# A change to a kernel

A Trainium2 kernel in Tile. Each change is traced through the code before it is run; then its result is given, and at the end why.

## The inputs

From the reference program:

~~~python
D_MODEL = 1024
BATCH = 1
SEQ = 512
DEPTH = 1
RET_HEADS = 8
RET_DK = 64
RET_DV = 128
DN_HEADS = 8
DN_DK = 128
DN_DV = 128
CHUNK = 128
SHORT_CONV = 4
FFN_CONV = 3
D_FF = 2816
ROPE_BASE = 10000.0
EPS = 1e-6
GN_EPS = 1e-5
RET_QK = RET_HEADS * RET_DK
RET_V = RET_HEADS * RET_DV
DN_QK = DN_HEADS * DN_DK
DN_V = DN_HEADS * DN_DV
SPLITS = (RET_QK, RET_QK, RET_V, RET_V, DN_QK, DN_QK, DN_V, DN_V, DN_HEADS, DN_HEADS, D_MODEL, D_MODEL)
D_IN = sum(SPLITS)
DN_CONV_CH = 2 * DN_QK + DN_V
kernel_name = "retention_gated_deltanet_convffn_hybrid"
_drawn_inputs = setup_inputs
def setup_inputs(seed: int = 0) -> dict:
    key = jax.random.key(seed)
    ks = jax.random.split(key, 20)
    f32 = jnp.float32
    nrm = lambda k, shape, s: jax.random.normal(k, shape, f32) * s
    dt = jnp.exp(jax.random.uniform(ks[6], (DEPTH, DN_HEADS), f32, np.log(1e-3), np.log(1e-1)))
    return {
        "x": jax.random.normal(ks[0], (BATCH, SEQ, D_MODEL), f32),
        "g_mix": 1.0 + nrm(ks[1], (DEPTH, D_MODEL), 0.05),
        "w_in": nrm(ks[2], (DEPTH, D_MODEL, D_IN), D_MODEL ** -0.5),
        "ret_norm_g": 1.0 + nrm(ks[3], (DEPTH, RET_V), 0.05),
        "dn_conv_w": nrm(ks[4], (DEPTH, SHORT_CONV, DN_CONV_CH), SHORT_CONV ** -0.5),
        "dn_a_log": jnp.log(jax.random.uniform(ks[5], (DEPTH, DN_HEADS), f32, 1.0, 16.0)),
        "dn_dt_bias": dt + jnp.log(-jnp.expm1(-dt)),
        "dn_norm_g": 1.0 + nrm(ks[7], (DEPTH, DN_DV), 0.05),
        "w_ret_br": nrm(ks[8], (DEPTH, RET_V, D_MODEL), RET_V ** -0.5),
        "w_dn_br": nrm(ks[9], (DEPTH, DN_V, D_MODEL), DN_V ** -0.5),
        "w_o": nrm(ks[10], (DEPTH, D_MODEL, D_MODEL), D_MODEL ** -0.5),
        "g_ffn": 1.0 + nrm(ks[11], (DEPTH, D_MODEL), 0.05),
        "w_up": nrm(ks[12], (DEPTH, D_MODEL, 2 * D_FF), D_MODEL ** -0.5),
        "ffn_conv_w": nrm(ks[13], (DEPTH, FFN_CONV, 2 * D_FF), FFN_CONV ** -0.5),
        "ffn_conv_b": nrm(ks[14], (DEPTH, 2 * D_FF), 0.01),
        "w_down": nrm(ks[15], (DEPTH, D_FF, D_MODEL), D_FF ** -0.5),
        "g_final": 1.0 + nrm(ks[16], (D_MODEL,), 0.05),
    }
def setup_inputs(seed=0):
    import zlib
    import numpy as np
    out = dict(_drawn_inputs(seed))
    spreads = {}
    factors = {'ret_norm_g': 3.634, 'dn_norm_g': 3.374, 'ffn_conv_b': 8.0}
    for name, (base, spread) in spreads.items():
        noise = np.random.default_rng([zlib.crc32(name.encode()), seed]).standard_normal(out[name].shape)
        drawn = base * np.exp(spread * noise) if base else spread * noise
        out[name] = __import__('jax').numpy.asarray(drawn.astype(out[name].dtype))
    for name, factor in factors.items():
        out[name] = (out[name] * factor).astype(out[name].dtype)
    return out
~~~

## The kernel

This version passes the check below.

~~~python
from contextlib import ExitStack
import numpy as np
import concourse.bacc as bacc
import concourse.bass as bass
import concourse.tile as tile
from concourse import bass_utils, mybir
F32 = mybir.dt.float32
F32R = mybir.dt.float32r
AF = mybir.ActivationFunctionType
ALU = mybir.AluOpType
PSUM = bass.MemoryType.PSUM
DRAM = bass.MemoryType.DRAM
P = 128
T = 512
D = 1024
NT = T // P
KT = D // P
H = 8
RDK = 64
DFF = 2816
NF = DFF // P
EPS = 1e-6
GN_EPS = 1e-5
DK_SCALE = 128 ** -0.5
RQ, RK, RV, RG, DQ, DK_, DV_, DZ, DB, GR, GD = (
    0, 512, 1024, 2048, 3072, 4096, 5120, 6144, 7168, 7184, 8208)
P_CW, P_RG, P_DG, P_FW, P_FB, P_BA, P_N = 0, 96, 104, 105, 237, 281, 409
C_ID, C_U, C_QD, C_VD, C_GC, C_RC, C_RS, C_N = 0, 128, 256, 768, 776, 780, 1036, 1292
def weight_blocks():
    b = []
    for h in range(H):
        b += [("c", "w_in", o + h * P) for o in (DK_, DQ, DV_)]
    for o in (RQ, RK, RV, RV + 512):
        b += [("r", "w_in", 2 * i, o) for i in range(4)]
    b += [("c", "w_in", DZ + c * P) for c in range(8)]
    b += [("c", "w_in", RG + c * P) for c in range(8)]
    for c in range(8):
        b += [("c", "w_in", GD + c * P), ("c", "w_in", GR + c * P),
              ("c", "w_dn_br", c * P), ("c", "w_ret_br", c * P)]
    for o in (0, 512):
        b += [("r", "w_o", 2 * i, o) for i in range(4)]
    for j in range(NF):
        b += [("c", "w_up", j * P), ("c", "w_up", DFF + j * P)]
    for o in (0, 512):
        b += [("r", "w_down", 2 * i, o) for i in range(NF // 2)]
    return b
BLOCKS = weight_blocks()
def body(nc, tc, ctx, io):
    vec, act, pe, pool, sp = nc.vector, nc.scalar, nc.tensor, nc.gpsimd, nc.sync
    const = ctx.enter_context(tc.tile_pool(name="const", bufs=1))
    heap = ctx.enter_context(tc.tile_pool(name="heap", bufs=1))
    wp = ctx.enter_context(tc.tile_pool(name="wp", bufs=1))
    mini = ctx.enter_context(tc.tile_pool(name="mini", bufs=1))
    psp = ctx.enter_context(tc.tile_pool(name="psp", bufs=8, space=PSUM))
    dram = ctx.enter_context(tc.tile_pool(name="dram", bufs=1, space=DRAM))
    mix = ExitStack()
    small = mix.enter_context(tc.tile_pool(name="small", bufs=1))
    late = []
    HEAP, HEAP2, RAWB, WB = 56, 20, 3, 4
    def S(name, dt=F32):
        return heap.tile([P, T], dt, name=name, tag="s", bufs=HEAP)
    def S2(name, dt=F32):
        return late[0].tile([P, T], dt, name=name, tag="s2", bufs=HEAP2)
    def s4(name, n=4, bufs=16):
        return mini.tile([P, n], F32, name=name, tag=f"n{n}", bufs=bufs)
    def PS(name):
        return psp.tile([P, T], F32, name=name, tag="ps")
    def v3(ap, n=4):
        return ap.rearrange("p (n f) -> p n f", n=n)
    def bc(ap, f=P):
        return ap.unsqueeze(2).to_broadcast([ap.shape[0], ap.shape[1], f])
    def ck(n, f=P):
        return slice(n * f, (n + 1) * f)
    clock = [0.0]
    tasks = []
    def spawn(gen, after=0.0):
        tasks.append([clock[0] + after, gen])
    def poll():
        for task in list(tasks):
            if task[0] <= clock[0]:
                try:
                    d = next(task[1])
                    task[0] = max(task[0], clock[0] - 1.0) + d
                except StopIteration:
                    tasks.remove(task)
    def passed(us):
        clock[0] += us
    def hold(cond):
        n = 0
        while not cond():
            passed(0.2)
            poll()
            n += 1
            assert n < 100000
    ready = {}
    traced = [0]
    def ensure(upto):
        while traced[0] <= min(upto, len(BLOCKS) - 1):
            i = traced[0]
            traced[0] += 1
            with tc.high_priority():
                raw = wp.tile([P, D], F32, name="wraw", tag="wraw", bufs=RAWB)
                sp.dma_start(raw, io["w"][i])
                hi = wp.tile([P, D], F32R, name="whi", tag="whi", bufs=WB)
                act.copy(hi, raw)
                lo = wp.tile([P, D], F32R, name="wlo", tag="wlo", bufs=WB)
                vec.tensor_tensor(lo, raw, hi.bitcast(F32), ALU.subtract)
            ready[i] = (hi, lo)
    cursor = [0]
    def take(kind):
        i = cursor[0]
        cursor[0] += 1
        assert BLOCKS[i][0] == kind
        ensure(i + WB)
        hi, lo = ready.pop(i)
        n = 8 if kind == "c" else 2
        return v3(hi, n), v3(lo, n)
    def mm3(ps, whi, wlo, xhi, xlo, start, stop):
        pe.matmul(ps, whi, xhi, start=start, stop=False)
        pe.matmul(ps, whi, xlo, start=False, stop=False)
        pe.matmul(ps, wlo, xhi, start=False, stop=stop)
    def dense_c(x, name):
        whi, wlo = take("c")
        ps = PS(name)
        for k in range(KT):
            mm3(ps, whi[:, k], wlo[:, k], x[0][k], x[1][k], k == 0, k == KT - 1)
            passed(0.65)
            poll()
        return ps
    def dense_r(pss, x, k0=0, nb=4, last=KT, done=None):
        for i in range(nb):
            whi, wlo = take("r")
            for t in range(NT):
                for kk in range(2):
                    k = k0 + 2 * i + kk
                    mm3(pss[t], x[0][k][:, ck(t)], x[1][k][:, ck(t)], whi[:, kk], wlo[:, kk],
                        k == 0, k == last - 1)
                    passed(0.65)
                if done and i == nb - 1:
                    spawn(done(t))
                poll()
    cst = const.tile([P, 256], F32, name="cst")
    cst2 = small.tile([P, C_N - 256], F32, name="cst2")
    prm = const.tile([P, P_N], F32, name="prm")
    ident = cst[:, C_ID:C_ID + P]
    umask = cst[:, C_U:C_U + P]
    ones = const.tile([P, P], F32, name="ones")
    vec.memset(ones, 1.0)
    mhalf = const.tile([P, 4], F32, name="mhalf")
    vec.memset(mhalf, -0.5)
    def rsqrt(out, ms):
        pool.tensor_tensor(out, ms, mhalf[:, :out.shape[1]], ALU.pow)
    def load_rows(src, n, S=S):
        g = [S(f"{n}{i}") for i in range(2)]
        for i in range(2):
            sp.dma_start(g[i], src[ck(i, T)].partition_broadcast(P))
        return g
    def row_scale(ssq):
        r = s4("rs", 2)
        vec.scalar_tensor_tensor(r[:, :1], ssq[:, :1], EPS, ssq[:, 1:], ALU.add, ALU.add)
        rsqrt(r[:, 1:], r[:, :1])
        return r[:, 1:]
    def half_ssq(ssq, i, half, junk):
        act.activation(junk, half, AF.Square, scale=1.0 / 32.0, accum_out=ssq[:, i:i + 1])
    def scale_rows(halves, rr, g, xs):
        for i in range(2):
            vec.scalar_tensor_tensor(xs[i], halves[i], rr, g[i], ALU.mult, ALU.mult)
    def split(dst_hi, dst_lo, src):
        act.copy(dst_hi, src)
        vec.tensor_tensor(dst_lo, src, dst_hi.bitcast(F32), ALU.subtract)
    def transpose4(src, name):
        pt = PS(name)
        for n in range(NT):
            pe.transpose(pt[:, ck(n)], src[:, ck(n)], ident)
        passed(0.43)
        return pt
    xv = io["x"].rearrange("(t p) d -> t p d", p=P)
    x_in = [[S(f"x{t}{i}") for i in range(2)] for t in range(NT)]
    for t in range(NT):
        for i in range(2):
            sp.dma_start(x_in[t][i], xv[t, :, ck(i, T)])
        if t == 0:
            gmix = load_rows(io["g_mix"], "gmix")
            sp.dma_start(cst, io["cst"][:, :256])
    sp.dma_start(prm, io["prm"])
    xs_all = []
    for t in range(NT):
        xs = [S(f"xs{t}{i}") for i in range(2)]
        ssq = s4("ssqx", 2)
        for i in range(2):
            half_ssq(ssq, i, x_in[t][i], xs[i])
        scale_rows(x_in[t], row_scale(ssq), gmix, xs)
        xs_all.append(xs)
    ensure(0)
    alog = const.tile([P, H], F32, name="alog")
    sp.dma_start(alog, io["dn_a_log"].partition_broadcast(P))
    dtb = const.tile([P, H], F32, name="dtb")
    sp.dma_start(dtb, io["dn_dt_bias"].partition_broadcast(P))
    ensure(1)
    sp.dma_start(cst2, io["cst"][:, 256:])
    ba_r = v3(prm[:, P_BA:P_BA + P], 8)
    ba_hi = const.tile([P, 8, 16], F32R, name="ba_hi")
    ba_lo = const.tile([P, 8, 16], F32R, name="ba_lo")
    split(ba_hi, ba_lo, ba_r)
    uhi = [S(f"uhi{k}", F32R) for k in range(KT)]
    ulo = [S(f"ulo{k}", F32R) for k in range(KT)]
    u = (uhi, ulo)
    for hf in range(2):
        for k2 in range(KT // 2):
            pt = PS("pt")
            for kk in range(2):
                k = 2 * k2 + kk
                for t in range(2):
                    pe.transpose(pt[:, ck(2 * kk + t)], xs_all[2 * hf + t][k // 4][:, ck(k % 4)], ident)
            for kk in range(2):
                k = 2 * k2 + kk
                split(uhi[k][:, ck(hf, 256)], ulo[k][:, ck(hf, 256)], pt[:, ck(kk, 256)])
    def t48(name):
        return const.tile([P, NT, H], F32, name=name)
    def hn(name):
        return const.tile([P, H, NT], F32, name=name)
    def flat(a):
        return a.rearrange("p h n -> p (h n)")
    beta, G, eG, egl, ekd = hn("beta"), hn("G"), hn("eG"), hn("egl"), hn("ekd")
    g_dram = dram.tile([32, P], F32, name="g_dram")
    e_dram = dram.tile([32, P], F32, name="e_dram")
    have = set()
    def decays(pba):
        ba_c = const.tile([16, T], F32, name="ba_c")
        act.copy(ba_c, pba[:16])
        yield 0.9
        pbt = PS("pbt")
        for t in range(NT):
            pe.transpose(pbt[:, ck(t, 16)], ba_c[:, ck(t)], ident[:16, :16])
        ba = const.tile([P, NT, 16], F32, name="ba")
        e = const.tile([P, NT, 16], F32, name="e")
        ea = const.tile([P, H], F32, name="ea")
        act.activation(ea, alog, AF.Exp)
        vec.tensor_copy(ba, pbt[:, :64].rearrange("p (t c) -> p t c", c=16))
        vec.tensor_tensor(ba[:, :, 8:], ba[:, :, 8:], dtb.unsqueeze(1).to_broadcast([P, NT, H]), ALU.add)
        vec.scalar_tensor_tensor(e, ba, -1.0, ba, ALU.mult, ALU.min)
        act.activation(e, e, AF.Exp)
        z, z2, pl = t48("z"), t48("z2"), t48("pl")
        ec = e[:, :, 8:]
        vec.tensor_scalar(z, ec, 2.0, None, ALU.add)
        vec.reciprocal(z, z)
        vec.tensor_tensor(z, z, ec, ALU.mult)
        vec.tensor_tensor(z2, z, z, ALU.mult)
        vec.tensor_scalar(pl, z2, 2.0 / 17.0, 2.0 / 15.0, ALU.mult, ALU.add)
        for m in (13, 11, 9, 7, 5, 3, 1):
            vec.tensor_tensor(pl, pl, z2, ALU.mult)
            vec.tensor_scalar(pl, pl, 2.0 / m, None, ALU.add)
        vec.tensor_tensor(pl, pl, z, ALU.mult)
        vec.scalar_tensor_tensor(pl, ba[:, :, 8:], 0.0, pl, ALU.max, ALU.add)
        gneg = hn("gneg")
        vec.scalar_tensor_tensor(gneg.rearrange("p h n -> p n h"), pl, -1.0,
                                 ea.unsqueeze(1).to_broadcast([P, NT, H]), ALU.mult, ALU.mult)
        num, den = t48("num"), t48("den")
        vec.scalar_tensor_tensor(num, ba[:, :, :8], 0.0, e[:, :, :8], ALU.is_ge, ALU.max)
        vec.tensor_scalar(den, e[:, :, :8], 1.0, None, ALU.add)
        vec.reciprocal(den, den)
        vec.tensor_tensor(beta.rearrange("p h n -> p n h"), num, den, ALU.mult)
        yield 6.0
        pg = PS("pg")
        pe.matmul(pg[:, :32], umask, flat(gneg), start=True, stop=True)
        pe.matmul(pg[:, 32:64], ones, flat(gneg), start=True, stop=True)
        gl = hn("gl")
        vec.tensor_copy(flat(G), pg[:, :32])
        vec.tensor_copy(flat(gl), pg[:, 32:64])
        vec.tensor_tensor(ekd, gl, G, ALU.subtract)
        act.activation(eG, G, AF.Exp)
        act.activation(egl, gl, AF.Exp)
        act.activation(ekd, ekd, AF.Exp)
        yield 1.5
        pgt = PS("pgt")
        pe.transpose(pgt[:32, :P], flat(G), ident)
        pe.transpose(pgt[:32, P:2 * P], flat(eG), ident)
        gt = const.tile([32, 2 * P], F32, name="gt")
        vec.tensor_copy(gt, pgt[:32, :2 * P])
        sp.dma_start(g_dram, gt[:, :P])
        sp.dma_start(e_dram, gt[:, P:])
        have.add("G")
    em, egb = {}, {}
    def row_of(d, h):
        return d[4 * h:4 * h + 4, :].rearrange("n f -> (n f)").partition_broadcast(P)
    def decay_tiles(hs):
        while "G" not in have:
            yield 0.3
        for h in hs:
            gb = S(f"gb{h}")
            sp.dma_start(gb, row_of(g_dram, h))
            for n in range(NT):
                vec.tensor_scalar(gb[:, ck(n)], gb[:, ck(n)], G[:, h, n:n + 1], None, ALU.subtract)
            vec.scalar_tensor_tensor(gb, gb, -1.0, gb, ALU.mult, ALU.min)
            act.activation(gb, gb, AF.Exp)
            em[h] = gb
            yield 0.0
    def conv_silu(ps, ci, name):
        w = prm[:, P_CW + 4 * ci:P_CW + 4 * ci + 4]
        acc = S(name)
        act.activation(acc, ps, AF.Identity, scale=w[:, 3:4])
        for j in (2, 1, 0):
            s = 3 - j
            vec.scalar_tensor_tensor(acc[:, s:], ps[:, :T - s], w[:, j:j + 1], acc[:, s:], ALU.mult, ALU.add)
        act.activation(acc, acc, AF.Silu)
        return acc
    GH = 4
    NS = GH * NT
    NP = 4 * NS
    tts = [small.tile([P, NT, P], F32, name=f"tt{i}") for i in range(GH)]
    tas = [small.tile([P, NT, 64], F32, name=f"ta{i}") for i in range(GH)]
    for tl in tts + tas:
        pool.memset(tl, 0.0)
    a_dram = [dram.tile([4, GH, NT, 32, 32], F32, name=f"a_dram{g}") for g in range(2)]
    x_dram = [dram.tile([4, GH, NT, 32, 32], F32, name=f"x_dram{g}") for g in range(2)]
    R32 = [ck(b, 32) for b in range(4)]
    heads = [dict(h=h, got=set()) for h in range(H)]
    def k_front(hd, ps):
        h = hd["h"]
        kT = hd["kT"] = conv_silu(ps, 8 + h, f"k{h}")
        yield 5.0
        pkk = PS("pkk")
        for n in range(NT):
            pe.matmul(pkk[:, ck(n)], kT[:, ck(n)], kT[:, ck(n)], start=True, stop=True)
        passed(0.87)
        A = hd["A"] = S(f"A{h}")
        ssk = s4("ssk")
        for n in range(NT):
            vec.scalar_tensor_tensor(A[:, ck(n)], pkk[:, ck(n)], 1.0, ident, ALU.mult, ALU.mult,
                                     accum_out=ssk[:, n:n + 1])
        vec.tensor_scalar(ssk, ssk, EPS, None, ALU.add)
        rk = s4("rk")
        rsqrt(rk, ssk)
        while h not in em:
            yield 0.3
        c1, c2, s = (mini.tile([P, 4], F32, name=n, tag=n, bufs=10) for n in ("c1", "c2", "sr"))
        vec.tensor_tensor(c1, beta[:, h], rk, ALU.mult)
        vec.tensor_tensor(s, c1, rk, ALU.mult)
        vec.scalar_tensor_tensor(c2, s, -1.0, eG[:, h], ALU.mult, ALU.mult)
        for n in range(NT):
            vec.scalar_tensor_tensor(A[:, ck(n)], pkk[:, ck(n)], s[:, n:n + 1], em[h][:, ck(n)], ALU.mult, ALU.mult)
        pool.affine_select(v3(em[h]), v3(em[h]), [[0, NT], [1, P]], ALU.is_ge, 0.0, base=0, channel_multiplier=-1)
        hd["c1"], hd["c2"] = c1, c2
        for b in range(4):
            sp.dma_start(a_dram[h // GH][b, h % GH].rearrange("n i j -> i n j"), v3(A)[R32[b], :, R32[b]])
        hd["got"].add("k")
    def q_front(hd, ps):
        h = hd["h"]
        gb = S(f"egb{h}")
        sp.dma_start(gb, row_of(e_dram, h))
        qT = hd["qT"] = conv_silu(ps, h, f"q{h}")
        yield 5.0
        pqt = transpose4(qT, "pqt")
        ssq = s4("ssqq")
        junk = S("junk")
        for n in range(NT):
            act.activation(junk[:, ck(n)], pqt[:, ck(n)], AF.Square, accum_out=ssq[:, n:n + 1])
        vec.tensor_scalar(ssq, ssq, EPS, None, ALU.add)
        rq = s4("rq")
        rsqrt(rq, ssq)
        rqs = hd["rqs"] = mini.tile([P, 4], F32, name="rqs", tag="rqs", bufs=10)
        vec.tensor_scalar(rqs, rq, DK_SCALE, None, ALU.mult)
        while "k" not in hd["got"]:
            yield 0.3
        pqk = PS("pqk")
        for n in range(NT):
            pe.matmul(pqk[:, ck(n)], hd["kT"][:, ck(n)], qT[:, ck(n)], start=True, stop=True)
        passed(0.87)
        hd["attn"] = em.pop(h)
        vec.tensor_tensor(hd["attn"], pqk, hd["attn"], ALU.mult)
        vec.tensor_tensor(qT, qT, gb, ALU.mult)
        hd["got"].add("q")
    def v_front(hd, ps):
        vT = conv_silu(ps, 16 + hd["h"], f"v{hd['h']}")
        yield 5.0
        while "k" not in hd["got"]:
            yield 0.3
        pvt = transpose4(vT, "pvt")
        hd["vtok"] = S(f"vtok{hd['h']}")
        vec.tensor_tensor(v3(hd["vtok"]), v3(pvt), bc(hd["c1"]), ALU.mult)
        hd["got"].add("v")
    def solve(g):
        group = heads[g * GH:(g + 1) * GH]
        while not all("k" in hd["got"] for hd in group):
            yield 0.3
        while g > 0 and not all("o" in hd["got"] for hd in heads[(g - 1) * GH:g * GH]):
            yield 0.3
        sa = [heap.tile([P, 32, 16], F32, name=f"sa{i}", tag="s", bufs=HEAP) for i in range(2)]
        adv = a_dram[g].rearrange("b h n i j -> (b h n) i j")
        for i in range(2):
            sp.dma_start(sa[i][:NP], adv[:, :, ck(i, 16)])
        xx = small.tile([P, 32, 32], F32, name="xx", tag="xx", bufs=1)
        tmp = small.tile([P, 32, 32], F32, name="xtmp", tag="xtmp", bufs=1)
        pool.memset(xx[:NP], 0.0)
        pool.memset(xx.rearrange("p a b -> p (a b)")[:NP, ::33], 1.0)
        yield 5.0
        for j in range(31):
            shp = [NP, j + 1, 31 - j]
            a = sa[j // 16][:NP, j + 1:, j % 16].unsqueeze(1).to_broadcast(shp)
            tv, xv_ = tmp[:NP, :j + 1, j + 1:], xx[:NP, :j + 1, j + 1:]
            vec.tensor_tensor(tv, a, xx[:NP, :j + 1, j:j + 1].to_broadcast(shp), ALU.mult)
            vec.tensor_tensor(xv_, xv_, tv, ALU.subtract)
            yield 0.6
        sp.dma_start(x_dram[g].rearrange("b h n i j -> (b h n) (i j)"), xx[:NP].rearrange("p a b -> p (a b)"))
        for i, hd in enumerate(group):
            for b in range(4):
                sp.dma_start(tts[i][R32[b], :, R32[b]], x_dram[g][b, i].rearrange("n j i -> j n i"))
        yield 5.5
        for i, hd in enumerate(group):
            spawn(solve_up(hd, i), i * 1.0)
    def solve_up(hd, i):
        tt, ta, A = tts[i], tas[i], v3(hd["A"])
        R = R32
        vec.transpose(ta[R[0], :, :32], tt[R[0], :, R[0]])
        vec.transpose(ta[R[1], :, 32:], tt[R[1], :, R[1]])
        vec.transpose(ta[R[2], :, :32], tt[R[2], :, R[2]])
        pm, pn = PS("pm0"), PS("pn0")
        for n in range(NT):
            c = ck(n, 32)
            pe.matmul(pm[:32, c], A[R[1], n, R[0]], tt[R[1], n, R[1]], start=True, stop=True)
            pe.matmul(pn[:32, c], A[R[3], n, R[2]], tt[R[3], n, R[3]], start=True, stop=True)
        passed(0.5)
        m1 = S("m1")
        vec.tensor_scalar(m1[R[0], :128], pm[:32, :128], -1.0, None, ALU.mult)
        vec.tensor_scalar(m1[R[2], :128], pn[:32, :128], -1.0, None, ALU.mult)
        yield 1.3
        pm, pn = PS("pm1"), PS("pn1")
        for n in range(NT):
            c = ck(n, 32)
            c2_ = slice(256 + n * 32, 288 + n * 32)
            pe.matmul(pm[:32, c], ta[R[0], n, :32], m1[R[0], c], start=True, stop=True)
            pe.matmul(pn[:32, c], ta[R[2], n, :32], m1[R[2], c], start=True, stop=True)
            pe.matmul(pm[:32, c2_], m1[R[0], c], ta[R[0], n, :32], start=True, stop=True)
        passed(0.7)
        act.copy(tt[R[0], :, R[1]], v3(pm[:32, :128]))
        act.copy(tt[R[2], :, R[3]], v3(pn[:32, :128]))
        act.copy(ta[R[1], :, :32], v3(pm[:32, 256:384]))
        yield 1.5
        pm = PS("pm2")
        for n in range(NT):
            pe.matmul(pm[:64, ck(n, 64)], A[64:, n, :64], tt[64:, n, 64:], start=True, stop=True)
        passed(0.45)
        vec.tensor_scalar(m1[:64, 128:384], pm[:64, :256], -1.0, None, ALU.mult)
        pkt = transpose4(hd["kT"], "pkt")
        hd["ktok"] = S(f"ktok{hd['h']}")
        vec.tensor_tensor(v3(hd["ktok"]), v3(pkt), bc(ekd[:, hd["h"]]), ALU.mult)
        yield 0.8
        pm = PS("pm3")
        for n in range(NT):
            pe.matmul(pm[:64, ck(n, 64)], ta[:64, n], m1[:64, 128 + n * 64:192 + n * 64], start=True, stop=True)
        passed(0.45)
        act.copy(tt[:64, :, 64:], v3(pm[:64, :256]))
        while not {"q", "v"} <= hd["got"]:
            yield 0.3
        yield 0.8
        yield from scan(hd, i)
    doT = {}
    def scan(hd, i):
        h = hd["h"]
        o = S(f"o{h}")
        ssqo = s4("ssqo")
        st = None
        for n in range(NT):
            c = ck(n)
            ps = v3(PS("psc"))
            R = hd["vtok"][:, c]
            if n > 0:
                pe.matmul(ps[:, 0], hd["kT"][:, c], st, start=True, stop=True)
                passed(0.22)
                R = small.tile([P, P], F32, name="R", tag="R", bufs=5)
                vec.scalar_tensor_tensor(R, ps[:, 0], hd["c2"][:, n:n + 1], hd["vtok"][:, c], ALU.mult, ALU.add)
                yield 0.6
            pe.matmul(ps[:, 1], tts[i][:, n], R, start=True, stop=True)
            passed(0.22)
            vn = small.tile([P, P], F32, name="vn", tag="vn", bufs=5)
            act.copy(vn, ps[:, 1])
            yield 0.6
            if n < NT - 1:
                pe.matmul(ps[:, 3], hd["ktok"][:, c], vn, start=True, stop=True)
            if n > 0:
                pe.matmul(ps[:, 2], hd["qT"][:, c], st, start=True, stop=False)
            pe.matmul(ps[:, 2], hd["attn"][:, c], vn, start=(n == 0), stop=True)
            passed(0.65)
            if n < NT - 1:
                sn = small.tile([P, P], F32, name="Sn", tag="Sn", bufs=8)
                if n == 0:
                    vec.tensor_copy(sn, ps[:, 3])
                else:
                    vec.scalar_tensor_tensor(sn, st, egl[:, h, n:n + 1], ps[:, 3], ALU.mult, ALU.add)
                st = sn
            act.activation(o[:, c], ps[:, 2], AF.Identity, scale=hd["rqs"][:, n:n + 1])
            junk = small.tile([P, P], F32, name="junk", tag="junk", bufs=2)
            act.activation(junk, o[:, c], AF.Square, accum_out=ssqo[:, n:n + 1])
            yield 0.6
        ms = s4("mso")
        vec.tensor_scalar(ms, ssqo, 1.0 / P, EPS, ALU.mult, ALU.add)
        r = s4("ro")
        rsqrt(r, ms)
        vec.tensor_tensor(v3(o), v3(o), bc(r), ALU.mult)
        hd["got"].add("o")
        yield 2.5
        pt = transpose4(o, "pot")
        d = S(f"doT{h}")
        act.activation(d, pt, AF.Identity, scale=prm[:, P_DG:P_DG + 1])
        doT[h] = d
        for key in ("kT", "qT", "A", "attn", "vtok", "ktok"):
            hd.pop(key)
    rc = cst2[:, C_RC - 256:C_RC].rearrange("p (t c) -> p t c", t=NT)
    rs = cst2[:, C_RS - 256:C_RS].rearrange("p (t c) -> p t c", t=NT)
    qdec = cst2[:, C_QD - 256:C_QD - 256 + T]
    vdec = cst2[:, C_VD - 256:C_VD - 248]
    gch = cst2[:, C_GC - 256:C_GC - 252]
    rqT, rkT, krot = [None] * NT, [None] * NT, [None] * NT
    rv = [[None, None] for _ in range(NT)]
    def rotary(ps, t, name):
        def hv(a):
            return a.rearrange("p (h c) -> p h c", c=64)
        x, y = S(name), S("roty")
        v, yv = hv(ps), hv(y)
        vec.tensor_tensor(hv(x), v, rc[:, t].unsqueeze(1).to_broadcast([P, 8, 64]), ALU.mult)
        vec.tensor_tensor(yv[:, :, :32], v[:, :, 32:], rs[:, t, :32].unsqueeze(1).to_broadcast([P, 8, 32]), ALU.mult)
        vec.tensor_tensor(yv[:, :, 32:], v[:, :, :32], rs[:, t, 32:].unsqueeze(1).to_broadcast([P, 8, 32]), ALU.mult)
        vec.tensor_tensor(x, x, y, ALU.add)
        return x
    def rq_front(pss):
        def done(t):
            x = rotary(pss[t], t, "qrot")
            yield 3.0
            pt = transpose4(x, "prqT")
            q = S(f"rqT{t}")
            vec.tensor_tensor(q, pt, qdec, ALU.mult)
            rqT[t] = v3(q)
        return done
    def rk_front(pss):
        def done(t):
            x = rotary(pss[t], t, f"krot{t}")
            yield 3.0
            pt = transpose4(x, "prkT")
            k = S(f"rkT{t}")
            act.copy(k, pt)
            rkT[t], krot[t] = v3(k), v3(x)
        return done
    def rv_front(c):
        def of(pss):
            def done(t):
                v = S(f"rv{t}{c}")
                vec.tensor_tensor(v3(v), v3(pss[t]), bc(vdec[:, 4 * c:4 * c + 4]), ALU.mult)
                rv[t][c] = v
                yield 0.0
            return done
        return of
    roT = {}
    states = {}
    def ret_scores(h):
        hp, e = divmod(h, 2)
        r = ck(e, 64)
        ps = PS("prs")
        for n in range(NT):
            pe.matmul(ps[:, ck(n)], rkT[n][r, hp], rqT[n][r, hp], start=True, stop=True)
        passed(0.87)
        sT = S("sT")
        vec.tensor_tensor(v3(sT), v3(ps), umask.unsqueeze(1).to_broadcast([P, NT, P]), ALU.mult)
        return sT
    def ret_state(hp):
        sts = states[hp] = [None]
        for n in range(NT - 1):
            vv = rv[n][hp // 2][:, slice((2 * hp % 4) * P, (2 * hp % 4 + 2) * P)]
            pk = PS("pkv")
            pe.matmul(pk[:, :256], krot[n][:, hp], vv, start=True, stop=True)
            passed(0.43)
            st = small.tile([P, P], F32, name="rS", tag="rS", bufs=7)
            for e in range(2):
                r = ck(e, 64)
                if n == 0:
                    vec.tensor_copy(st[r], pk[r, ck(e)])
                else:
                    vec.tensor_tensor(st[r], pk[r, ck(e)], sts[n][r], ALU.add)
            act.activation(st, st, AF.Identity, scale=gch[:, hp:hp + 1])
            sts.append(st)
            yield 0.4
    def ret_out(h, sT):
        hp, e = divmod(h, 2)
        r = ck(e, 64)
        po = PS("pro")
        st6 = small.tile([P, NT, 6], F32, name="st6", tag="st6", bufs=4)
        mv = small.tile([P, NT, 2], F32, name="mv", tag="mv", bufs=4)
        for n in range(NT):
            vv = rv[n][hp // 2][:, ck(h % 4)]
            pe.matmul(po[:, ck(n)], sT[:, ck(n)], vv, start=True, stop=(n == 0))
            if n > 0:
                pe.matmul(po[:, ck(n)], rqT[n][r, hp], states[hp][n][r], start=False, stop=True)
        passed(1.5)
        for n in range(NT):
            vec.bn_stats(st6[:, n], po[:, ck(n)])
        for n in range(NT):
            vec.bn_aggr(mv[:, n], st6[:, n])
        rr, var = s4("rgn"), s4("rvar")
        vec.tensor_scalar(var, mv[:, :, 1], GN_EPS, None, ALU.add)
        rsqrt(rr, var)
        ro = S("ro")
        for n in range(NT):
            vec.tensor_scalar(ro[:, ck(n)], po[:, ck(n)], mv[:, n, 0:1], rr[:, n:n + 1], ALU.subtract, ALU.mult)
        yield 4.0
        pt = transpose4(ro, "proT")
        d = S(f"roT{h}")
        act.activation(d, pt, AF.Identity, scale=prm[:, P_RG + h:P_RG + h + 1])
        roT[h] = d
    def ret_back():
        while any(a is None for a in (*rqT, *rkT, *(b for a in rv for b in a))):
            yield 0.3
        yield 1.0
        for hp in range(4):
            sTs = []
            for h in (2 * hp, 2 * hp + 1):
                sTs.append(ret_scores(h))
                yield 1.0
            yield from ret_state(hp)
            yield 0.5
            for h in (2 * hp, 2 * hp + 1):
                spawn(ret_out(h, sTs[h % 2]))
                yield 2.0
            yield 1.0
        for key in (rqT, rkT, krot, rv):
            key.clear()
    pba = PS("pba")
    for hf in range(2):
        for k in range(KT):
            c = ck(hf, 256)
            mm3(pba[:16, c], ba_hi[:, k], ba_lo[:, k], uhi[k][:, c], ulo[k][:, c], k == 0, k == KT - 1)
    spawn(decays(pba))
    spawn(decay_tiles(range(GH)), 10.0)
    for h, hd in enumerate(heads):
        if h == GH - 1:
            spawn(decay_tiles(range(GH, H)))
        for f, n in ((k_front, "pk"), (q_front, "pq"), (v_front, "pv")):
            ps = dense_c(u, n)
            spawn(f(hd, ps))
        if h % GH == GH - 1:
            spawn(solve(h // GH))
    for front in (rq_front, rk_front, rv_front(0), rv_front(1)):
        pss = [PS("pr") for _ in range(NT)]
        dense_r(pss, u, done=front(pss))
    spawn(ret_back())
    dd, rr_ = ([None] * 8, [None] * 8), ([None] * 8, [None] * 8)
    def gate_out(ps, c, src, x, name):
        sz = S("sz")
        act.activation(sz, ps, AF.Silu)
        while c not in src:
            yield 0.3
        vec.tensor_tensor(sz, sz, src.pop(c), ALU.mult)
        hi, lo = S(f"{name}h{c}", F32R), S(f"{name}l{c}", F32R)
        split(hi, lo, sz)
        x[0][c], x[1][c] = hi, lo
    for src, x, name in ((doT, dd, "dd"), (roT, rr_, "rr")):
        for c in range(8):
            spawn(gate_out(dense_c(u, "pz"), c, src, x, name))
    hold(lambda: not tasks)
    mix.close()
    late.append(ctx.enter_context(tc.tile_pool(name="heap2", bufs=1, reuse_waits="tile")))
    m = ([None] * 8, [None] * 8)
    def merge(c, sgs, pys):
        for sg, py in zip(sgs, pys):
            vec.tensor_tensor(sg, sg, py, ALU.mult)
        vec.tensor_tensor(sgs[0], sgs[0], sgs[1], ALU.add)
        hi, lo = S2(f"mh{c}", F32R), S2(f"ml{c}", F32R)
        split(hi, lo, sgs[0])
        m[0][c], m[1][c] = hi, lo
        yield 0.0
    for c in range(8):
        sgs, pys = [], []
        for _ in range(2):
            ps = dense_c(u, "pgate")
            sg = S2("sg")
            act.activation(sg, ps, AF.Sigmoid)
            sgs.append(sg)
        for x in (dd, rr_):
            pys.append(dense_c(x, "py"))
        spawn(merge(c, sgs, pys))
    hold(lambda: not tasks)
    gffn = load_rows(io["g_ffn"], "gffn")
    h1 = [[S(f"h1_{t}{i}") for i in range(2)] for t in range(NT)]
    for t in range(NT):
        for i in range(2):
            sp.dma_start(h1[t][i], xv[t, :, ck(i, T)])
    u2hi = [S(f"u2hi{k}", F32R) for k in range(KT)]
    u2lo = [S(f"u2lo{k}", F32R) for k in range(KT)]
    ssqs = [s4("ssq1", 2) for _ in range(NT)]
    def o_done(pss, i):
        def done(t):
            vec.tensor_tensor(h1[t][i], pss[t], h1[t][i], ALU.add)
            junk = S("junk")
            half_ssq(ssqs[t], i, h1[t][i], junk)
            if i == 0:
                return
            xs = [S("hs0"), S("hs1")]
            scale_rows(h1[t], row_scale(ssqs[t]), gffn, xs)
            yield 3.5
            for k4 in range(2):
                pt = transpose4(xs[k4], "pt")
                for kk in range(4):
                    k = 4 * k4 + kk
                    split(u2hi[k][:, ck(t)], u2lo[k][:, ck(t)], pt[:, ck(kk)])
        return done
    for i in range(2):
        pss = [PS("po") for _ in range(NT)]
        dense_r(pss, m, done=o_done(pss, i))
    hold(lambda: not tasks)
    u2 = (u2hi, u2lo)
    def ffn_conv(ps, ci):
        w = prm[:, P_FW + 3 * ci:P_FW + 3 * ci + 3]
        acc = S2("acc")
        act.activation(acc, ps, AF.Identity, scale=w[:, 2:3], bias=prm[:, P_FB + ci:P_FB + ci + 1])
        for j in (1, 0):
            s = 2 - j
            vec.scalar_tensor_tensor(acc[:, s:], ps[:, :T - s], w[:, j:j + 1], acc[:, s:], ALU.mult, ALU.add)
        return acc
    ahi, alo = [], []
    for j in range(NF):
        a = ffn_conv(dense_c(u2, "pa"), j)
        act.activation(a, a, AF.Silu)
        b = ffn_conv(dense_c(u2, "pb"), NF + j)
        vec.tensor_tensor(b, a, b, ALU.mult)
        SA = S if j < 15 else S2
        hi, lo = SA(f"ah{j}", F32R), SA(f"al{j}", F32R)
        split(hi, lo, b)
        ahi.append(hi)
        alo.append(lo)
    aa = (ahi, alo)
    gfin = load_rows(io["g_final"], "gfin")
    ov = io["out"].rearrange("(t p) d -> t p d", p=P)
    ssqf = [s4("ssqf", 2) for _ in range(NT)]
    def f_done(pss, i):
        def done(t):
            vec.tensor_tensor(h1[t][i], pss[t], h1[t][i], ALU.add)
            junk = S("junk")
            half_ssq(ssqf[t], i, h1[t][i], junk)
            if i == 0:
                return
            xs = [S("os0"), S("os1")]
            scale_rows(h1[t], row_scale(ssqf[t]), gfin, xs)
            for k in range(2):
                sp.dma_start(ov[t, :, ck(k, T)], xs[k])
            yield 0.0
        return done
    for i in range(2):
        pss = [PS("pd") for _ in range(NT)]
        dense_r(pss, aa, 0, NF // 2, NF, f_done(pss, i))
    hold(lambda: not tasks)
def constants():
    f8 = np.float64
    idx = np.arange(P, dtype=f8)
    c = np.zeros((P, C_N), np.float32)
    c[:, C_ID:C_ID + P] = np.eye(P)
    c[:, C_U:C_U + P] = idx[:, None] <= idx[None, :]
    gamma = 1.0 - 2.0 ** (-5.0 - np.arange(H, dtype=f8))
    qd = gamma[:, None] ** (idx[None, :] + 1.0) * RDK ** -0.5
    for hp in range(4):
        for e in range(2):
            c[64 * e:64 * e + 64, C_QD + hp * P:C_QD + (hp + 1) * P] = qd[2 * hp + e]
            c[64 * e:64 * e + 64, C_GC + hp] = gamma[2 * hp + e] ** P
    c[:, C_VD:C_VD + H] = gamma[None, :] ** -(idx[:, None] + 1.0)
    inv = (np.float32(10000.0) ** (-np.arange(0, RDK, 2, dtype=np.float32) / np.float32(RDK))).astype(np.float32)
    ang = (np.arange(T, dtype=np.float32)[:, None] * inv[None, :]).astype(f8)
    cos = np.concatenate([np.cos(ang)] * 2, 1).reshape(NT, P, RDK).transpose(1, 0, 2)
    sin = np.concatenate([-np.sin(ang), np.sin(ang)], 1).reshape(NT, P, RDK).transpose(1, 0, 2)
    c[:, C_RC:C_RC + 256] = cos.reshape(P, 256)
    c[:, C_RS:C_RS + 256] = sin.reshape(P, 256)
    return c
def pack_weights(ws):
    w = np.empty((len(BLOCKS), P, D), np.float32)
    for i, b in enumerate(BLOCKS):
        if b[0] == "c":
            m = ws[b[1]][:, b[2]:b[2] + P].reshape(KT, P, P)
        else:
            m = ws[b[1]][b[2] * P:(b[2] + 2) * P, b[3]:b[3] + 512].reshape(2, P, 512)
        w[i] = m.transpose(1, 0, 2).reshape(P, D)
    return w
def pack_params(dn_conv_w, ret_norm_g, dn_norm_g, ffn_conv_w, ffn_conv_b, w_in):
    p = np.empty((P, P_N), np.float32)
    p[:, P_CW:P_CW + 96] = dn_conv_w.T.reshape(24, P, 4).transpose(1, 0, 2).reshape(P, 96)
    p[:, P_RG:P_RG + 8] = ret_norm_g.reshape(8, P).T
    p[:, P_DG] = dn_norm_g
    p[:, P_FW:P_FW + 132] = ffn_conv_w.T.reshape(44, P, 3).transpose(1, 0, 2).reshape(P, 132)
    p[:, P_FB:P_FB + 44] = ffn_conv_b.reshape(44, P).T
    p[:, P_BA:P_BA + P] = w_in[:, DB:DB + 16].reshape(KT, P, 16).transpose(1, 0, 2).reshape(P, P)
    return p
def kernel(**inputs):
    a = {k: np.asarray(v) for k, v in inputs.items()}
    ws = {k: a[k][0] for k in ("w_in", "w_dn_br", "w_ret_br", "w_o", "w_up", "w_down")}
    arrays = {
        "x": np.ascontiguousarray(a["x"][0]),
        "w": pack_weights(ws),
        "prm": pack_params(a["dn_conv_w"][0], a["ret_norm_g"][0], a["dn_norm_g"][0],
                           a["ffn_conv_w"][0], a["ffn_conv_b"][0], ws["w_in"]),
        "cst": constants(),
        "g_mix": np.ascontiguousarray(a["g_mix"][0]),
        "g_ffn": np.ascontiguousarray(a["g_ffn"][0]),
        "g_final": np.ascontiguousarray(a["g_final"]),
        "dn_a_log": np.ascontiguousarray(a["dn_a_log"][0]),
        "dn_dt_bias": np.ascontiguousarray(a["dn_dt_bias"][0]),
    }
    nc = bacc.Bacc("TRN2", target_bir_lowering=False, num_devices=1)
    io = {k: nc.dram_tensor(k, v.shape, F32, kind="ExternalInput").ap() for k, v in arrays.items()}
    io["out"] = nc.dram_tensor("out", (T, D), F32, kind="ExternalOutput").ap()
    with tile.TileContext(nc) as tc:
        with ExitStack() as ctx:
            body(nc, tc, ctx, io)
    r = bass_utils.run_bass_kernel_spmd(nc, [arrays], core_ids=[0])
    return r.results[0]["out"].reshape(1, T, D)
~~~

## The check

Each version is built for the chip and then run in the instruction-level simulator with its race detector on. The run must end, and the outputs must be finite and agree with the reference within bounds. A version can fail by a data race, a semaphore race, a deadlock, NaN or inf, wrong values, a read of memory that it has not written, or a refusal by the build. The simulator fills memory that was never written with NaN and refuses most reads of bytes that still belong to an earlier tile. Tile gives a tile its slot at its first write; tiles of one tag take their slots in the order in which the code first writes them, while other ready work may be reordered; a deadlock over slots is found when the kernel is built.

## Change 1, to the kernel above

~~~diff
--- before.py
+++ after.py
@@ -98,20 +98,19 @@
         while traced[0] <= min(upto, len(BLOCKS) - 1):
             i = traced[0]
             traced[0] += 1
-            with tc.high_priority():
-                raw = wp.tile([P, D], F32, name="wraw", tag="wraw", bufs=RAWB)
-                sp.dma_start(raw, io["w"][i])
-                hi = wp.tile([P, D], F32R, name="whi", tag="whi", bufs=WB)
-                act.copy(hi, raw)
-                lo = wp.tile([P, D], F32R, name="wlo", tag="wlo", bufs=WB)
-                vec.tensor_tensor(lo, raw, hi.bitcast(F32), ALU.subtract)
+            raw = wp.tile([P, D], F32, name="wraw", tag="wraw", bufs=RAWB)
+            sp.dma_start(raw, io["w"][i])
+            hi = wp.tile([P, D], F32R, name="whi", tag="whi", bufs=WB)
+            act.copy(hi, raw)
+            lo = wp.tile([P, D], F32R, name="wlo", tag="wlo", bufs=WB)
+            vec.tensor_tensor(lo, raw, hi.bitcast(F32), ALU.subtract)
             ready[i] = (hi, lo)
     cursor = [0]
     def take(kind):
         i = cursor[0]
         cursor[0] += 1
         assert BLOCKS[i][0] == kind
-        ensure(i + WB)
+        ensure(i + WB - 1)
         hi, lo = ready.pop(i)
         n = 8 if kind == "c" else 2
         return v3(hi, n), v3(lo, n)
@@ -804,6 +803,8 @@
     io["out"] = nc.dram_tensor("out", (T, D), F32, kind="ExternalOutput").ap()
     with tile.TileContext(nc) as tc:
         with ExitStack() as ctx:
+            ET = mybir.EngineType
+            ctx.enter_context(tc.manual_schedule(engines={ET.PE,ET.Activation,ET.DVE,ET.Pool}))
             body(nc, tc, ctx, io)
     r = bass_utils.run_bass_kernel_spmd(nc, [arrays], core_ids=[0])
     return r.results[0]["out"].reshape(1, T, D)
~~~

### Trace

1. The diff, in order.
   - `ensure` loses `with tc.high_priority():`. The tags `wraw` (3 slots), `whi` and `wlo` (4 each) are unchanged.
   - `take` calls `ensure(i + WB - 1)` instead of `ensure(i + WB)`.
   - `ctx.enter_context(tc.manual_schedule(engines={ET.PE,ET.Activation,ET.DVE,ET.Pool}))` wraps `body`. By its name and argument, those four engines issue in the order traced; SP is not listed. The printed lines do not define the call.

2. What the third hunk changes for slots. A first write takes a slot, and the slot returns only after the old tile's last accessor. A free scheduler can hold a late first write back and run other ready work. On an engine issuing in traced order, that write blocks everything behind it. So, for each tag, keeping the tiles live at any traced point within `bufs` is the safe condition.

3. Weight slots. With the old `i + WB`, block 4's `whi` would be written before block 0's matmuls are traced: five live in four slots. With `i + WB - 1`, take(0) traces only up to block 3 and take(1) traces block 4, which needs block 0's slot, whose matmuls are already traced. The middle and the end behave the same, and `min(upto, len(BLOCKS) - 1)` bounds the last trips. `ready.pop(i)` always finds block i. `wraw` i+3 follows both readers of `wraw` i. The weights close.

4. Tag `s`, 56 slots, early phase. `x_in` 8 + `gmix` 2 + `xs` 8 = 18; then `xs` 8 + `uhi`/`ulo` 16 = 24. The 16 `u` tiles stay live to the last `dense_c(u, "pgate")`.

5. Tag `s` while group 0 scans, about when head 6 is projected.
   - u 16, `gb4..7` 4, group 0 kT/attn/qT/vtok/ktok/o 24, head 4 and head 5 with kT/A/qT/vtok 8: 52.
   - Head 6's `kT` and `A` make 54. Its `egb` and `qT` come at about the 17th poll.
   - Group 0's scans began about poll 6, so by then some `ktok` tiles (last used at n = 2) have gone. The count is near 56 but does not clearly pass it.

6. Where does group 1's solve fall against the retention projections? `solve(1)` is spawned before the first `dense_r`. `poll()` makes one `next` per task. `dense_r` polls once per `t`, so 16 times per front, at least 1.3 us apart.
   - Poll 1: `sa` is loaded, `yield 5.0`.
   - About poll 5: j = 0. Each `yield 0.6` costs one poll, so j = 30 is about poll 35.
   - Poll 36: the DMAs, then `yield 5.5`. The catch-up term allows at most 1 us, so about poll 40 spawns the four `solve_up` tasks.
   - `solve_up` for i = 0: steps at polls 41, 42, 43, 44. Scan n = 0 runs at 45 and 46, n = 1 at 47..49, n = 2 at 50..52, n = 3 at 53..55.
   - Fronts: rq is polls 1..16, rk 17..32, rv(0) 33..48, rv(1) 49..64.

7. Live `s` tiles at poll 44.
   - `uhi`, `ulo`: 16.
   - `doT0..3`: 4, unread until `gate_out`, after the four fronts' `dense_r` calls.
   - `rqT`, `rkT`, `krot`: 12, kept for `ret_back`, which is spawned after the fourth front.
   - Group 1 `kT`, `qT`, `attn`, `vtok`: 16.
   - Group 1 `A` or its successor `ktok`: 4. `A` ends at the pm2 matmuls just before `ktok` is written.
   - That is 52. The `m1` tiles add up to 4: at most 56.

8. Next polls. `rv_front(0)` writes `S(f"rv{t}{c}")` at polls 45, 46, 47, 48, four tiles read only by `ret_back`. Each head's `m1` ends at the pm3 matmuls, and its `o` is first written two polls later. By poll 48 or 49 there are 52 + 4 (`o`) + 4 (`rv`) = 60 against `HEAP` = 56.
   Does anything leave meanwhile? `ktok` is last read at n = 2, poll 52 at the earliest; `kT` and `vtok` at n = 3; `attn` and `qT` at the end of n = 3. `sa` and the rotary temporaries are already uncounted. Nothing saves the four slots.

9. Does this rest on fine timing? If the scans ran later, rv(1) would add four more. They cannot run earlier than 36 polls of solve stepping plus the 5.5 us pause. `rv{t}0` would have to come after the scans release tiles, and it does not.

10. The wait cycle. The 57th first write is a DVE `tensor_tensor` into an `rv` tile or an ACT `activation` into `o`. It waits for a slot held by, for instance, `ktok` of a group 1 head. That tile's last matmul needs `vn` from ACT and `st` from DVE, both traced later behind the blocked engine's instruction: ACT makes `o` and then the next `vn`, DVE makes `rv` and then `R` and `sn`. `manual_schedule` makes ScalarE and VectorE issue in the order traced, so nothing overtakes. Under free ordering, the `rv` write could be held while the scans finished, which fits the earlier version running.

11. PSUM, 8 slots. `k_front` holds `pkk` across a wait for `em`, but `em` is ready by then. At polls 49..55, four `pss` plus up to four `psc` give 8; no ninth is evident. The region is tight, with no separate finding.

12. Other tags. `n4` has 16 buffers; `rk`, `ssk` and `rq` are short, and four `ssqo` are long. `R` and `vn` have 5 for four scans, and `Sn` has 8 for two per scan. The `mix.close()` hand-over follows `hold(lambda: not tasks)`. Values, shapes and operands are unchanged, so wrong values or illegal operands are not suggested.

13. Weighing. The weight prefetch is correctly shortened, but the large heap tag relied on reordering. About 60 live tiles against 56 slots in traced order hold on any timing the emulated clock gives. The forecast is that the build's slot assignment finds a deadlock around the rv(0) front and group 1's scans. The remaining doubt is the unseen semantics of `manual_schedule`.

Verdict before the run: it deadlocks (chance of passing: 16 in 100).

### Result

The version deadlocked.

~~~text
DeadlockException: Deadlock detected!
Tile wraw_3545 (needed by I-3546, InstDMACopy from kernel.py::102) is waiting for a slot of tag 'wraw' (without tag= or offset=, a tile's tag is its name) of pool 'wp' (bufs=3); all of that tag's slots are held by wraw_3264, wraw_3381, wraw_3482.
Tile o7_3204 (needed by I-3234, InstActivation from kernel.py::490) is waiting for a slot of tag 's' of pool 'heap' (bufs=56); all of that tag's slots are held by doT0_2118, doT1_2125, doT2_2158, doT3_2165, gb4_952, gb5_963, gb6_974, gb7_985, k4_1206, k5_1426, k6_1989, k7_2273, krot0_2744, krot1_2758, krot2_2772, ktok4_3057, ktok5_3070, ktok6_3083, ktok7_3137, o4_3151, o5_3157, o6_3163, q4_1290, q5_1521, q6_2169, q7_2341, rkT0_2791, rkT1_2798, rkT2_2829, rkT3_2844, rqT0_2583, rqT1_2590, rqT2_2621, rqT3_2636, rv00_3175, rv10_3210, uhi0_167, uhi1_168, uhi2_169, uhi3_170, uhi4_171, uhi5_172, uhi6 [cut]
If the tiles on a line above must be live at the same time, raise bufs= for their tag or give some of them another tag.
  line 804, in kernel: with tile.TileContext(nc) as tc:
~~~

## Trying a fix

Steps 8 and 10 found this. Tag `s` holds 56 tiles, `rv00` and `rv10` included, when ACT's I-3234 must first write `o7`; `wraw_3545` waits behind it. The listed krots stop at `krot2`: `krot3` is already dead. The manual schedule exposed the overlap, so this fix separates the phases in its traced order.

~~~diff
--- before.py
+++ after.py
@@ -637,4 +637,5 @@
         if h % GH == GH - 1:
             spawn(solve(h // GH))
+    hold(lambda: not tasks)
     for front in (rq_front, rk_front, rv_front(0), rv_front(1)):
         pss = [PS("pr") for _ in range(NT)]
~~~

Group 1's solve and scans now trace before any retention tile, at about 44 live `s` tiles. The fronts then add 20 to `u` and eight `doT` tiles, plus temporaries. Recounting `ret_back` against the `doT` gates gives about 53 of 56. The FFN reaches 54. No space is added and the scan tags stay within bounds; those tight later counts are the main risk. Chance of passing: 85 in 100.

The patched version passed the check.

The run confirms that tracing the retention fronts after group 1's scans clears the deadlock. It does not test the forecast's counts, nor was the patched version run on a chip. The patch cures the fault but adds more order than needed: the rq and rk fronts, which steps 6 and 8 place before those scans, are no longer traced among the steps of group 1's solve. A `hold` before `rv_front(0)` might do, untested. "The fronts then add 20" is 19 at the end, since `krot3` has ended.

## Why change 1 failed

The deciding rule, from the message: a first write needs a free slot of its tag. On an engine that issues as traced, a slot can come free for that write only if its holder's last accessor does not itself wait on work traced behind the write on that engine.

Before the change, free ordering could hold such a write back while the scans ran on and released their tiles, so the same tag and the same `bufs` sufficed.

On a chip. The build stops while the instructions are being ordered, so no program exists and nothing reaches a chip.

The trace in hindsight. The forecast was right, and by the real cause. Steps 7 and 8 decided it: live `s` tiles at group 1's scans beside the `rv(0)` front.

Step 7 is false in "`rqT`, `rkT`, `krot`: 12": `ret_state` reads `krot` only for `range(NT - 1)`, so `krot3` ends at its transpose and the count is 11. "That is 52" is then 51, and "at most 56" is 55. Step 8's "60 against `HEAP` = 56", repeated as about 60 in step 13, is 59.

Step 10 left open whether an `rv` or an `o` write blocks; the message names `o7`. The doubt over `manual_schedule`, an unprinted call, is settled only as far as this deadlock goes: the patched version keeps the call for all four engines and passes.

To carry over. When a change puts engines into traced order, count the tiles of each large tag live together at every point of interleaved generator tasks, down to the last reader of each, and compare with `bufs`; a count that free ordering survived may deadlock.
